# A change to a kernel

A Trainium2 kernel in raw Bass. Each change is traced through the code before it is run; then its result is given, and at the end why.

## The inputs

From the reference program:

~~~python
D_MODEL = 1024
BATCH = 1
SEQ = 256
DEPTH = 2
GRID_W = 64
CTX_LEN = 256
NORM_EPS = 1e-6
RW_HEAD_DIM = 64
RW_DIM = D_MODEL // 2
RW_HEADS = RW_DIM // RW_HEAD_DIM
RW_LORA_W = 32
RW_LORA_A = 32
RW_LORA_G = 96
RW_GN_EPS = 64e-5
RW_COLS = 3 * RW_DIM + 2 * RW_LORA_W + 2 * RW_LORA_A + RW_LORA_G
RW_SPLITS = (RW_DIM, 2 * RW_DIM, 3 * RW_DIM, 3 * RW_DIM + 2 * RW_LORA_W, 3 * RW_DIM + 2 * RW_LORA_W + 2 * RW_LORA_A)
MB_HEAD_DIM = 64
MB_DIM = D_MODEL // 2
MB_HEADS = MB_DIM // MB_HEAD_DIM
MB_GROUPS = 2
MB_STATE = 128
MB_CONV = 5
MB_CHUNK = 128
MB_XBC = MB_DIM + 2 * MB_GROUPS * MB_STATE
MB_COLS = MB_DIM + MB_XBC + 2 * MB_HEADS
MB_SPLITS = (MB_DIM, MB_DIM + MB_XBC)
MIX_IN = RW_COLS + MB_COLS
MIX_OUT = RW_DIM + MB_DIM
NA_HEAD_DIM = 64
NA_HEADS = D_MODEL // NA_HEAD_DIM
NA_KH = 8
NA_KW = 16
NA_QB = 16
NA_KB = 32
D_FF = 2816
N_EXPERTS = 8
TOP_K = 2
CONV_WIDTH = 3
D_CONV = 512
N_DIFF_HEADS = 4
DIFF_QK_DIM = 64
DIFF_V_DIM = 128
N_FOURIER_GROUPS = 8
def setup_inputs(seed=0):
    out = dict(first_inputs(seed))
    for name, value in second_inputs(seed + 1).items():
        if name != "x":
            out[name + "_2"] = value
    return out
def setup_inputs(seed=0):
    import zlib
    import numpy as np
    out = dict(_drawn_inputs(seed))
    spreads = {}
    factors = {'rw_w_up': 5.039,
     'rw_k_k': 2.896,
     'rw_k_a': 2.956,
     'rw_gn_w': 5.097,
     'rw_gn_b': 19.76,
     'mb_conv_b': 4.258,
     'mb_d': 4.603,
     'mb_norm_w': 2.811,
     'na_rpb': 27.257,
     'moe_router_b': 17.977,
     'ctx_2': 3.707,
     'ada_b_2': 5.807,
     'lambda_qk_2': 8.0,
     'subln_g_2': 8.0}
    for name, (base, spread) in spreads.items():
        noise = np.random.default_rng([zlib.crc32(name.encode()), seed]).standard_normal(out[name].shape)
        drawn = base * np.exp(spread * noise) if base else spread * noise
        out[name] = jnp.asarray(drawn.astype(out[name].dtype))
    for name, factor in factors.items():
        out[name] = (out[name] * factor).astype(out[name].dtype)
    return out
~~~

## The kernel

This version passes the check below. Parts that the changes do not touch are left out, as marked.

~~~python
import math
from contextlib import ExitStack
import numpy as np
import concourse.bass as bass
from concourse import mybir
F32 = mybir.dt.float32
ALU = mybir.AluOpType
ACT = mybir.ActivationFunctionType
AX = mybir.AxisListType
P = 128
D = 1024
KT = D // P
TC = 256
TL = 256
T = TC + TL
NCH = T // P
# ... lines 17 to 20 left out
HD = 64
# ... lines 22 to 69 left out
CONSTS = [("ident", 128), ("mean", 128), ("head", 128), ("upper", 128), ("upper_in", 128),
# ... lines 71 to 82 left out
def constants():
# ... lines 84 to 86 left out
    c["ident"] = i == t
    c["mean"] = np.full((P, P), 1.0 / D)
    c["ones"] = np.ones((P, P))
    c["count"] = np.broadcast_to(t, (P, P))
    c["one"] = np.broadcast_to(np.arange(64) == 31, (P, 64))
    c["head"] = i // HD == t // HD
    c["heads"] = i % 32 == 16 * (t // HD)
# ... lines 94 to 104 left out
    n = np.arange(TL)
    ang = 2 * np.pi * ((n[:, None] * n[None, :]) % TL) / TL
    norm = 1 / math.sqrt(TL * P)
    c["dft_c"] = (norm * np.cos(ang)).reshape(2, P, TL).transpose(1, 0, 2).reshape(P, 512)
    c["dft_s"] = (-norm * np.sin(ang)).reshape(2, P, TL).transpose(1, 0, 2).reshape(P, 512)
# ... lines 110 to 127 left out
    c["first"] = np.broadcast_to((b < a).reshape(1, 64), (P, 64))
    return np.ascontiguousarray(
        np.concatenate([np.asarray(c[n], np.float32) for n, _ in CONSTS], 1))
def plan_slots(w):
# ... lines 132 to 145 left out
    add("mix_out", w["mix_w_out"][0], 0, KT, by(0, D))
# ... lines 147 to 150 left out
    add("ffn2", w["ffn_w2"][0], 0, FT, by(0, D, P))
    add("qkv", w["na_w_qkv"][0], 0, KT, by(0, 3 * D))
    add("na_out", w["na_w_out"][0], 0, KT, by(0, D))
# ... lines 154 to 156 left out
    add("out2", w["w_out_mix_2"][0], 0, KT, by(0, D))
# ... lines 158 to 164 left out
    add("fourier", w["w_out_fourier_2"][0], 0, KT, by(0, D))
# ... lines 166 to 172 left out
    def did(self, engine, *names):
        self.count[engine] = self.count.get(engine, 0) + 1
        for name in names:
            assert (engine, name) not in self.values, (engine, name)
            self.values[engine, name] = self.count[engine]
        return 1
    def at(self, engine, name):
        return 1 if self.known is None else self.known[engine, name]
# ... lines 181 to 187 left out
def build(nc, w, out, counts, stop="end"):
    did, at, now = counts.did, counts.at, counts.now
    PE, AC, VE, GP = "tensor", "scalar", "vector", "gpsimd"
    PEM, ACM, VEM = "tensor, experts", "scalar, experts", "vector, experts"
    slots, first = plan_slots(w)
    with ExitStack() as ctx:
# ... lines 194 to 198 left out
        def cut(t, start, *dims):
            n = int(np.prod(dims))
            ap = t[:, start:start + n]
            if len(dims) == 2:
                ap = ap.rearrange("p (a b) -> p a b", a=dims[0])
            if len(dims) == 3:
                ap = ap.rearrange("p (a b c) -> p a b c", a=dims[0], b=dims[1])
            if len(dims) == 4:
                ap = ap.rearrange("p (a b c d) -> p a b c d", a=dims[0], b=dims[1], c=dims[2])
            return ap
        consts, cols, rows = sb("consts", NCONST), sb("cols", NCOL), sb("rows", NROW)
        h_t, a_t, mix_t = sb("h", KT * T), sb("a", KT * T), sb("mix", KT * T)
        hT, aT, mix = (cut(t, 0, KT, T) for t in (h_t, a_t, mix_t))
# ... lines 212 to 218 left out
        bank = [ctx.enter_context(nc.psum_tensor(f"bank{b}", [P, 512], F32))[:, :] for b in range(8)]
# ... lines 220 to 227 left out
        ident = const("ident")
# ... lines 229 to 233 left out
        pe_done, act_done, vec_done = sem("pe_done"), sem("act_done"), sem("vec_done")
# ... lines 235 to 282 left out
        gate, bonus = cut(a_t, 0, 4, T), cut(a_t, 2048, 4, T)
# ... lines 284 to 311 left out
        xs, us = take("mix", 2, P), take("mix", 2, P)
        stt_ = take("mix", 2, P)
        state = take("mix", 8, P)
        G = cut(arena, 0, FT, T)
        sg = [tmpA, tmpB]
        chunk = [cut(arena, FT * T + 1024 * i, 4, 256) for i in range(CHUNKS)]
        sums = [cut(mix_t, 512 * ((i + 4) % SUMS), 2, 256) for i in range(SUMS)]
        later_rows = arena[:, 15360:15872]
        ROWS_BANK, TURNED_BANK = 6, 7
        q1 = cut(arena, 0, KT, TL)
        k1 = cut(mix_t, 0, KT, T)
        v1 = cut(arena, 2048, NCH, D)
        rb = cut(arena, 6144, 16, 6 * GRID_W)
        prt = [arena[:, 12288 + T * i:12288 + T * i + T] for i in range(7)] + [tmpA]
# ... lines 326 to 332 stand in the diff
        gT = cut(arena, 2880, 2, GROUPS_OF, PART)
        yp, pgt = cut(arena, 5184, GROUPS_OF, 256), cut(arena, 5952, GROUPS_OF, 256)
        pm, pgw = cut(arena, 6720, 2, CAP), cut(arena, 6912, GROUPS_OF, 2, P)
        sgm = [cut(arena, 7680 + PART * i, PART) for i in range(2)]
        atok = cut(arena, 8384, 2, D)
        m_slots = [ring_t[:, MCOLS * i:MCOLS * i + MCOLS] for i in range(12)]
        m_slots += [arena[:, 13056 + MCOLS * i:13056 + MCOLS * i + MCOLS] for i in range(2)]
        UP_BANKS = ((0, 1, 2, 3, 4, 5), (6, 7, 0, 1, 2, 3))
        Y_BANKS = (6, 7, 5)
        lg, gates, ge, rank, chosen = (cut(small, 16 * i, 2, NE) for i in range(5))
        cmp_, cm2 = cut(small, 80, 2, NE, NE), cut(small, 208, 2, NE, NE)
        mx, sm = small[:, 336:338], small[:, 338:340]
        place = cut(small, 340, 2, NE)
        over, order = small[:, 356:372], small[:, 372:388]
# ... lines 347 to 349 left out
        gb = cut(arena, 0, 4, TL)
        gc = cut(arena, 1024, 4, TL)
        vp = cut(arena, 2048, 4, TL + 2)
        q2, k2 = cut(arena, 3080, 4, TL), cut(arena, 4104, 4, T)
# ... lines 354 to 357 left out
        DIFF_UNITS = [(hd, qt) for hd in range(4) for qt in range(2)]
        neg2, sum2, rec2 = (cut(small, 300 + 16 * i, 8, 2) for i in range(3))
        ratio2, ss2, scale2 = (small[:, 348 + 8 * i:356 + 8 * i] for i in range(3))
        rt = cut(arena, 12296, 2, TL)
# ... lines 362 to 364 left out
        G2 = cut(arena, 0, F2T, TL)
# ... lines 366 to 375 left out
        def _(sy):
# ... lines 377 to 414 left out
            while s < len(slots):
# ... lines 416 to 436 left out
                if s == first["ffn"]:
# ... lines 438 to 442 left out
                    sy.wait_ge(pe_done, at(PE, ("yr turned", 3)))
# ... lines 444 to 454 left out
                if s == first["moe"]:
# ... lines 456 to 460 left out
                    def block_in(e, expert):
                        one = bass.ds(expert, 1)
                        for i in range(ITEMS):
# ... lines 464 to 470 left out
                            else:
# ... lines 472 to 474 left out
                                dst = dst[:, 0:D]
# ... lines 476 to 498 left out
        def _(pe):
# ... lines 500 to 517 left out
            def keep_busy(n):
                for _ in range(n):
                    mm(bank[7][:, 0:256], ident, const("cs128", 256), start=True, stop=True,
                       skip_group_check=True)
# ... lines 522 to 544 left out
            def ada_tiles(k, ws, first_k, last_k):
                for t in range(4):
                    i = mm(bank[7][32 * t:32 * t + 2, :], csil[:, 0, k, :], ws[:, 512 * t:512 * t + 512],
                           start=first_k, stop=last_k, skip_group_check=True)
                return i
            def ada_turned(r):
                pe.wait_ge(act_done, at(AC, ("ada rows", r)))
                pick = ident[0:98, :].rearrange("p (t c) -> p t c", c=32)[:, :, 0:2]
                for q in range(4):
                    i = mm(bank[6][:, 8 * q:8 * q + 8], ada_rows[:, q * P:q * P + P], pick,
                           start=True, stop=True, skip_group_check=True)
                i.then_inc(pe_done, did(PE, ("ada turned", r)))
# ... lines 557 to 573 left out
            for half in range(2):
                s = first["zg"] + half
                ws = full(s)
                for c in range(NCH):
                    for k in range(KT):
                        if half == 0 and c == 0:
                            normed(0, k)
                        i = mm(bank[2 + c][:, half * 256:half * 256 + 256], aT[:, k, c * P:c * P + P],
                               ws[:, k, :], start=(k == 0), stop=(k == KT - 1),
                               skip_group_check=True)
# ... lines 584 to 586 left out
            for c in range(NCH):
                for k in range(KT):
                    i = mm(bank[6][:, 16 * c:16 * c + 16], aT[:, k, c * P:c * P + P], ws[:, k, :],
                           start=(k == 0), stop=(k == KT - 1), skip_group_check=True)
# ... lines 591 to 593 left out
            def turned(name, src, b, sources=4):
                for m in range(sources):
                    i = nc.tensor.transpose(bank[b][:, m * P:m * P + P], src(m), ident)
                i.then_inc(pe_done, did(PE, name))
            def rkv_tile(n, ks=range(KT)):
                s, m = first["rkv"] + n // 2, 96 if RKV[n] == 13 else P
                ws = full(s)
                for k in ks:
                    i = mm(bank[RKV_BANK[n]][0:m, :], ws[:, k, n % 2 * P:n % 2 * P + m], aT[:, k, :],
                           start=(k == 0), stop=(k == KT - 1), skip_group_check=True)
                if k == KT - 1:
                    i.then_inc(pe_done, did(PE, ("rkv", n), *([("slot", s)] if n % 2 else [])))
            def turned_x(c):
                turned(("xt", c), lambda m: xb[:, m, c * P:c * P + P], 2 + c % 2)
            def turned_b(c):
                turned(("bt", c), lambda m: xb[:, 4 + m, c * P:c * P + P], 4 + c % 2, 2)
# ... lines 610 to 618 left out
            for g in range(2):
                for c in range(NCH):
                    cs_ = slice(c * P, c * P + P)
                    i = mm(bank[g][:, c * P:c * P + P], xb[:, 4 + g, cs_], xb[:, 6 + g, cs_],
                           start=True, stop=True, skip_group_check=True)
# ... lines 624 to 641 left out
            for d in range(2):
                for step in range(NCH):
# ... lines 644 to 673 left out
                    if step:
                        for g in range(2):
                            i = mm(bank[3][:, 256 * g:256 * g + 256], xb[:, 6 + g, cs_],
                                   st_m[:, 256 * g:256 * g + 256], start=True, stop=True,
                                   skip_group_check=True)
                        i.then_inc(pe_done, did(PE, ("y off", u)))
                    pe.wait_ge(vec_done, at(VE, ("mt", u)))
                    for h in range(8):
                        i = mm(bank[2][:, h * HD:h * HD + HD], mt[:, h, :],
                               xdt[:, c, h * HD:h * HD + HD], start=True, stop=True,
                               skip_group_check=True)
                    i.then_inc(pe_done, did(PE, ("y diag", u)))
                    pe.wait_ge(vec_done, at(VE, ("xd2", u)))
                    for g in range(2):
                        i = mm(bank[4][:, 256 * g:256 * g + 256], bt[:, c, g * P:g * P + P],
                               xd2[:, 256 * g:256 * g + 256], start=True, stop=True,
                               skip_group_check=True)
# ... lines 691 to 728 left out
            for j in range(4):
                turned(("ym turned", j), lambda m: ym[:, m, j * P:j * P + P], LATE_BANKS[0][j])
            pe.wait_ge(act_done, at(AC, ("ic", 1, 3)))
            pe.wait_ge(vec_done, at(VE, ("shift", 13)))
            for c in range(NCH):
                turned(("vt", c), lambda m: v_[:, m, c * P:c * P + P], LATE_BANKS[1][c])
# ... lines 735 to 758 left out
            def by_token(u):
                pe.wait_ge(vec_done, at(VE, ("kh", u)))
                for m in range(4):
                    i = nc.tensor.transpose(bank[5][:, m * P:m * P + P],
                                            (bh if m < 2 else kh)[:, m % 2, :], ident)
                i.then_inc(pe_done, did(PE, ("bkt", u)))
            def grams(u):
                pe.wait_ge(act_done, at(AC, ("bkt", u)))
                pe.wait_ge(vec_done, at(VE, ("ar r", u)))
                for jj in range(2):
                    for banks, src in (((6, 1), bh), ((0, 5), kh)):
                        for q in range(2):
                            hp = slice(64 * q, 64 * q + 64)
                            i = mm(bank[banks[q]][:, 256 * jj:256 * jj + 256], src[hp, jj, :],
                                   ar[u % 2][hp, jj, :], start=True, stop=True, skip_group_check=True)
                i.then_inc(pe_done, did(PE, ("grams", u)))
            def grams_a(u):
                pe.wait_ge(vec_done, at(VE, ("bb", u, 1)))
                for jj in range(2):
                    for q in range(2):
                        hp = slice(64 * q, 64 * q + 64)
                        i = mm(bank[(6, 1)[q]][:, P * jj:P * jj + P], ar[u % 2][hp, jj, 0:P],
                               bh[hp, jj, :], start=True, stop=True, skip_group_check=True)
                i.then_inc(pe_done, did(PE, ("A", u)))
            def two(b, o, lhs, rhs):
                for m in range(2):
                    i = mm(bank[b][:, o + P * m:o + P * m + P], lhs[:, m, :], rhs[:, m, :],
                           start=True, stop=True, skip_group_check=True)
# ... lines 787 to 799 left out
            def bridge(u, lv, p):
                if p == 0:
                    pe.wait_ge(vec_done, at(VE, ("bm", u, lv)))
                pe.wait_ge(vec_done, at(VE, (("T8 turned", u, p), ("Tm turned", u, 0, p), ("Tm", u, 1, p))[lv]))
# ... lines 804 to 814 left out
            for u, (d, c, pg) in enumerate(UNITS):
# ... lines 816 to 819 left out
                for p in range(2):
                    pe.wait_ge(act_done, at(AC, ("E2", u, p)))
                    grown("T2", u, p, half_of(ED, 1, p, 0), 0)
                    pe.wait_ge(vec_done, at(VE, ("E2 turned", u, p)))
                    squared("E4", u, p, 1)
                for p in range(2):
# ... lines 826 to 828 left out
                    pe.wait_ge(vec_done, at(VE, ("E4 turned", u, p)))
# ... lines 830 to 845 left out
                for jj in range(2):
                    mm(bank[0][:, P * jj:P * jj + P], ar[u % 2][:, jj, 0:P],
                       sin_[u % 2][:, jj, :], start=True, stop=False,
                       skip_group_check=True)
                    for q in range(2):
                        h = 4 * pg + 2 * jj + q
                        i = mm(bank[0][:, P * jj + HD * q:P * jj + HD * q + HD],
                               kb[u % 2][:, 2 * q + jj, 0:P],
                               vt[:, c, h * HD:h * HD + HD],
                               start=False, stop=True, skip_group_check=True)
# ... lines 856 to 868 left out
                for jj in range(2):
                    mm(bank[5][:, P * jj:P * jj + P], ar[u % 2][:, jj, P:2 * P],
                       sin_[u % 2][:, jj, :], start=(jj == 0), stop=False, skip_group_check=True)
                    for q in range(2):
                        h = 4 * pg + 2 * jj + q
                        mm(bank[5][:, P * jj + HD * q:P * jj + HD * q + HD],
                           kb[u % 2][:, 2 * q + jj, P:2 * P], vt[:, c, h * HD:h * HD + HD],
                           start=False, stop=False, skip_group_check=True)
# ... lines 877 to 879 left out
                for jj in range(2):
                    for q in range(2):
                        i = mm(bank[0][:, P * jj + HD * q:P * jj + HD * q + HD],
                               half_of(TD, 0, q, 1)[:, jj, :], xs[:, jj, HD * q:HD * q + HD],
                               start=True, stop=True, skip_group_check=True)
# ... lines 885 to 888 left out
                for jj in range(2):
                    j = 2 * pg + jj
                    mm(bank[6][:, P * jj:P * jj + P], bkt[u % 2][:, jj, :], us[:, jj, :],
                       start=True, stop=False, skip_group_check=True)
                    i = mm(bank[6][:, P * jj:P * jj + P], bkt[u % 2][:, 2 + jj, :],
                           vt[:, c, j * P:j * P + P], start=False, stop=True,
                           skip_group_check=True)
                i.then_inc(pe_done, did(PE, ("s", u)))
                for jj in range(2):
                    for q in range(2):
                        i = mm(bank[5][:, P * jj + HD * q:P * jj + HD * q + HD],
                               bb[u % 2][:, 2 * q + jj, P:2 * P], us[:, jj, HD * q:HD * q + HD],
                               start=False, stop=True, skip_group_check=True)
                i.then_inc(pe_done, did(PE, ("y", u)))
            def mix_part(j, ks):
                sl = first["mix_out"] + j // 2
                ws = full(sl)
                for k in ks:
# ... lines 907 to 909 left out
                    i = mm(bank[MIX_BANKS[j % 5]], ws[:, k, j % 2 * P:j % 2 * P + P], src,
                           start=(k == 4), stop=(k == 3), skip_group_check=True)
# ... lines 912 to 916 left out
            for j in range(4):
                if j >= 2:
                    pe.wait_ge(act_done, at(AC, ("gn", j - 2)))
                turned(("yr turned", j), lambda m: yt[:, m, j * P:j * P + P], 5 + j % 2)
# ... lines 921 to 928 left out
            def sum_up(g):
                for q in QUADS_OF[g]:
# ... lines 931 to 933 left out
                    for t in range(4):
                        n = 4 * q + t
                        pe.wait_ge(vec_done, at(VE, ("chunk", 2 * n + 1)))
                        i = mm(bank[ROWS_BANK][32 * t:32 * t + 32, :], const("one", 64)[:, 31 - m:63 - m],
                               sums[n % SUMS].rearrange("p s n -> p (s n)"), start=(m == 0), stop=(m == 5),
                               skip_group_check=True)
                    i.then_inc(pe_done, did(PE, ("summed", q)))
            def turn_later(g):
                if g in LAYER_AT:
# ... lines 943 to 946 left out
                    turned(("later", of), lambda m: later_rows[:, m * P:m * P + P], TURNED_BANK)
# ... lines 948 to 989 left out
            for half in range(4):
                s = first["qkv"] + 8 + half
                ws = full(s)
                for c in range(NCH):
                    if n >= 2:
                        pe.wait_ge(act_done, at(AC, ("v1", n - 2)))
# ... lines 996 to 998 left out
                    i.then_inc(pe_done, did(PE, ("v1", n), *([("slot", s)] if c == 3 else [])))
                    n += 1
            pe.wait_ge(act_done, at(AC, ("v1", 15)))
            pe.wait_ge(act_done, at(AC, ("k1", 7)))
            def scores(u):
                j, qt = NA_UNITS[u]
                for q in range(2):
                    hp = slice(64 * q, 64 * q + 64)
                    if u >= 2:
                        pe.wait_ge(act_done, at(AC, ("exp1", u - 2, q)))
                    i = mm(bank[2 * (u % 2) + q], q1[hp, j, qt * P:qt * P + P], k1[hp, j, :],
                           start=True, stop=True)
                i.then_inc(pe_done, did(PE, ("s1", u)))
            def weights_turned(u):
                for q in range(2):
                    pe.wait_ge(act_done, at(AC, ("exp1", u, q)))
                    if u:
                        pe.wait_ge(act_done, at(AC, ("pt1", u - 1, q)))
# ... lines 1017 to 1038 stand in the diff
                if u + 1 < n_units:
                    scores(u + 1)
# ... lines 1041 to 1051 stand in the diff
                add_tile("norm mean", 13, k, hT[:, k, CTX], 2)
            def beside(j):
                square_in(3, LAT, j)
                if j == 1:
                    squares_in(13, CTX)
            product("na out", first["na_out"], 4, o1, slice(0, TL), [4, 5],
                    lambda j: pe.wait_ge(vec_done, at(VE, ("na res", j))), then=beside)
            per = at(PEM, ("per", "moe"))
            counts.count[PEM] = per
            mm(bank[7][:, 0:8], const("ones"), const("count", 8), start=True, stop=True
               ).then_inc(pe_moe, per)
            pe.wait_ge(router_in, 16)
            ws = router_w
            for c in range(2):
                for k in range(KT):
                    if c == 0:
                        normed(3, k)
                    i = mm(bank[1][:, 8 * c:8 * c + 8], aT[:, k, TC + c * P:TC + c * P + P],
                           ws[:, k, :], start=(k == 0), stop=(k == KT - 1), skip_group_check=True)
            i.then_inc(pe_done, did(PE, "router"))
            for n in range(4):
                c, f0 = n // 2, 4 * (n % 2)
                for m in range(4):
                    i = nc.tensor.transpose(bank[2 + n][:, m * P:m * P + P],
                                            aT[:, f0 + m, TC + c * P:TC + c * P + P], ident)
                i.then_inc(pe_done, did(PE, ("atok", n)))
            pe.wait_ge(vec_done, at(VE, "chosen"))
            mm(bank[6][:, 0:8], const("upper"), chosen[:, 0, :], start=True, stop=True,
               skip_group_check=True)
            mm(bank[6][:, 8:16], const("upper"), chosen[:, 1, :], start=True, stop=False,
               skip_group_check=True)
            mm(bank[6][:, 8:16], const("ones"), chosen[:, 0, :], start=False, stop=True,
               skip_group_check=True)
            for c in range(2):
                i = mm(bank[6][:, 16:24], const("ones"), chosen[:, c, :], start=(c == 0),
                       stop=(c == 1), skip_group_check=True)
# ... lines 1088 to 1091 left out
            def gather():
                for g in range(GROUPS_OF):
                    for c in range(2):
                        for q in range(4):
                            i = mm(bank[4 * (g // 2)][32 * q:32 * q + 32, 256 * (g % 2):256 * (g % 2) + 256],
                                   pm[:, c, 32 * g:32 * g + 32], by_tile(atok[:, c, :], q),
                                   start=(c == 0), stop=(c == 1), skip_group_check=True)
                return i
            def outputs_back():
                for half in range(2):
                    for g in range(GROUPS_OF):
                        for q in range(4):
                            tq = slice(32 * q, 32 * q + 32)
                            i = mm(bank[q][:, 256 * half:256 * half + 256], yp[tq, g, P * half:P * half + P],
                                   pgt[tq, g, :], start=(g == 0), stop=(g == GROUPS_OF - 1),
                                   skip_group_check=True)
# ... lines 1108 to 1111 left out
            def expert_block(e, mark):
# ... lines 1113 to 1123 left out
                for p in range(2):
                    for k in range(KT):
                        ws = [landed(16 * p + 2 * k + i) for i in range(2)]
                        for g in range(GROUPS_OF):
# ... lines 1128 to 1134 left out
                            for i_ in range(2):
                                b = bank[UP_BANKS[p][2 * g + i_]]
                                for t in range(4):
                                    i = mm(b[32 * t:32 * t + 32, 0:PART], ac_[:, g, 32 * k:32 * k + 32],
                                           by_tile(ws[i_], t), start=(k == 0),
                                           stop=(k == KT - 1), skip_group_check=True)
# ... lines 1141 to 1144 left out
                for n, (p, c) in enumerate(DOWN):
                    ws = landed(32 + n)
                    for g in range(GROUPS_OF):
# ... lines 1148 to 1152 left out
                        for q in range(4):
                            i = mm(bank[Y_BANKS[g]][32 * q:32 * q + 32, 0:256],
                                   gT[:, p, g, 32 * c:32 * c + 32],
                                   ws[:, 256 * q:256 * q + 256], start=(n == 0),
                                   stop=(n == len(DOWN) - 1), skip_group_check=True)
# ... lines 1158 to 1162 left out
                    if n == 14:
                        of_vec(("h", KT - 1))
                        of_vec("Pg")
                        for g in range(GROUPS_OF):
                            for c in range(2):
                                i = nc.tensor.transpose(bank[1 + g // 2][:, 256 * (g % 2) + c * P:
                                                                         256 * (g % 2) + c * P + P],
                                                        pgw[:, g, c, :], ident)
                        i.then_inc(pe_moe, mark(PEM, "gates turned"))
# ... lines 1172 to 1187 left out
            def context_keys(j):
                ws = full(first["kv2"] + j // 2)
                o = 256 * (j % 2)
                for k in range(KT):
                    i = mm(bank[6 + j // 2][:, o:o + 256], ws[:, k, j % 2 * P:j % 2 * P + P], aT[:, k, CTX],
                           start=(k == 0), stop=(k == KT - 1), skip_group_check=True)
                if j % 2:
                    i.then_inc(pe_done, did(PE, ("k2 ctx", j // 2)))
            def context_values(c):
                for half in range(2):
                    ws = full(first["kv2"] + 2 + half)
                    for k in range(KT):
                        i = mm(bank[5 - c][:, 256 * half:256 * half + 256], aT[:, k, c * P:c * P + P],
                               ws[:, k, :], start=(k == 0), stop=(k == KT - 1), skip_group_check=True)
# ... lines 1202 to 1211 left out
            def turn(n):
# ... lines 1213 to 1216 left out
                mm(bank[6 + n % 2][:, 0:TL], const("turn"), src, start=True, stop=True
                   ).then_inc(pe_done, did(PE, ("turn", n)))
            for j in range(4):
# ... lines 1220 to 1223 left out
                for k in range(KT):
                    if j == 0:
                        normed(5, k)
                    i = mm(bank[2 + j % 2][:, 0:TL], ws[:, k, j % 2 * P:j % 2 * P + P], aT[:, k, LAT],
# ... lines 1228 to 1245 left out
            def scores2(w_):
                hd, qt = DIFF_UNITS[w_]
                for cp in range(2):
# ... lines 1249 to 1251 left out
                    i = mm(bank[2 * (w_ % 2) + cp], q2[hp, hd, qt * P:qt * P + P], k2[hp, hd, :],
                           start=True, stop=True)
                i.then_inc(pe_done, did(PE, ("s2", w_)))
            def weights_turned2(w_):
# ... lines 1256 to 1258 left out
                turned(("pt2", w_), lambda m: pd[:, w_ % 2, m * P:m * P + P], 4 + w_ % 2)
            def values2(w_):
                hd, qt = DIFF_UNITS[w_]
# ... lines 1262 to 1265 left out
                for m in range(NCH):
                    i = mm(bank[6 + w_ % 2][:, o:o + P], pt2[:, w_ % 2, m, :], v2[:, m, hd * P:hd * P + P],
                           start=(m == 0), stop=(m == NCH - 1), skip_group_check=True)
# ... lines 1269 to 1278 left out
            for i in range(2):
                pe.wait_ge(vec_done, at(VE, ("o2 scaled", i)))
                turned(("o2 turned", i), lambda m: o2[:, 4 * i + m, :], i)
# ... lines 1282 to 1292 left out
            def mlp(i, st):
# ... lines 1294 to 1300 left out
                for n in range(KT):
                    if n >= 2:
                        pe.wait_ge(vec_done, at(VE, (("mlp", i), n - 2)))
                    for half in range(2):
                        s = first["mlp2", i, n, half]
                        ws = full(s)
                        for k in range(16):
                            j = mm(bank[4 + n % 2][:, 0:TL], ws[:, k, :], G2[:, 16 * half + k, :],
# ... lines 1309 to 1321 left out
            for c in range(2):
                for g in range(0, KT, 2):
                    if n >= 2:
                        pe.wait_ge(act_done, at(AC, ("fab", n - 2)))
                    for m in range(2):
                        if c == 0:
                            normed(9, g + m)
                        i = mm(bank[2 + n % 2][:, 256 * m:256 * m + 256],
                               aT[:, g + m, TC + c * P:TC + c * P + P], const("cs128", 256),
                               start=True, stop=True, skip_group_check=True)
# ... lines 1332 to 1334 left out
            dft = (cut(const("dft_c", 512), 0, 2, TL), cut(const("dft_s", 512), 0, 2, TL))
            for g in range(KT):
                if g >= 2:
                    pe.wait_ge(act_done, at(AC, ("fm", g - 2)))
                for c in range(2):
                    for part in range(2):
                        i = mm(bank[4 + g % 2][:, 0:TL], fab[:, c, g, part * P:part * P + P],
# ... lines 1342 to 1347 left out
        def _(ac):
# ... lines 1349 to 1481 left out
            for j in range(4):
                ac.wait_ge(pe_done, at(PE, ("ym turned", j)))
# ... lines 1484 to 1533 left out
            for j in range(4):
                ac.wait_ge(pe_done, at(PE, ("yr turned", j)))
# ... lines 1536 to 1580 left out
            for n in range(16):
                ac.wait_ge(pe_done, at(PE, ("v1", n)))
# ... lines 1583 to 1615 left out
            act(small[:, 700:701], ident[:, 0:1], ACT.Copy).then_inc(ac_moe, per)
# ... lines 1617 to 1687 left out
            ac.wait_ge(pe_done, at(PE, ("o2 turned", 0)))
# ... lines 1689 to 1728 left out
        def _(ve):
            V = nc.vector
            def wide(ap, *shape):
                return ap.broadcast_to([P, *shape])
# ... lines 1733 to 1759 left out
            def op(name, ins):
                ins.then_inc(vec_done, did(VE, name))
                ve.wait_ge(vec_done, now(VE))
# ... lines 1763 to 1772 left out
            def ada_out(r):
                ve.wait_ge(pe_done, at(PE, ("ada turned", r)))
# ... lines 1775 to 1888 left out
            for d in range(2):
# ... lines 1890 to 1897 left out
                for step in range(NCH):
# ... lines 1899 to 1921 left out
                    V.tensor_tensor(cut(xd2, 0, 8, HD), cut(xdt[:, c, :], 0, 8, HD),
                                    wide(dcs[:, :, None], 8, HD), ALU.mult
# ... lines 1924 to 1933 left out
                    if step:
                        if step == 1 and d == 0:
                            ve.wait_ge(act_done, at(AC, "ecs"))
                        op(("off", u), V.tensor_tensor(
                            cut(dec_t, 0, 8, HD), cut(bank[3], 0, 8, HD),
                            wide(ecs[:, c, d, :][:, :, None], 8, HD), ALU.mult))
                        op(("y2", u), V.tensor_tensor(ym[:, c, :], ym[:, c, :], dec_t[:, 0:512], ALU.add))
                        op(("st", u), V.tensor_tensor(cut(st_m, 0, 8, HD), cut(st_m, 0, 8, HD),
                                                      wide(etot[:, :, None], 8, HD), ALU.mult))
# ... lines 1943 to 1953 left out
            for c in range(NCH):
                op(("dx", c), V.tensor_tensor(cut(tmp[:, c, :], 0, 8, HD), cut(xt[:, c, :], 0, 8, HD),
                                              wide(row("mb_d", 8)[:, :, None], 8, HD), ALU.mult))
# ... lines 1957 to 1991 left out
            V.tensor_tensor(flat, flat, wide(small[:, 416:424][:, :, None], 8, 256), ALU.mult
# ... lines 1993 to 2032 left out
            def masked(u, q):
                m_t = const("lower" if UNITS[u][0] else "upper", 256)
                ve.wait_ge(pe_done, at(PE, ("grams", u)))
                for name, b, dst in (("bb", (6, 1)[q], bb), ("kb", (0, 5)[q], kb)):
                    V.tensor_tensor(dst[u % 2][:, 2 * q:2 * q + 2, :], cut(bank[b], 0, 2, 256),
                                    wide(m_t[:, None, :], 2, 256), ALU.mult
                                    ).then_inc(vec_done, did(VE, (name, u, q)))
            def masked_a(u, q):
                m_a = const("upper" if UNITS[u][0] else "lower")
                ve.wait_ge(pe_done, at(PE, ("A", u)))
                V.tensor_tensor(dm[u % 2][:, 2 * q:2 * q + 2, :], cut(bank[(6, 1)[q]], 0, 2, P),
                                wide(m_a[:, None, :], 2, P), ALU.mult
                                ).then_inc(vec_done, did(VE, ("dm", u, q)))
            diag = wide(const("diag16")[:, None, None, :], 2, 2, P)
            eye = wide(ident[:, None, None, :], 2, 2, P)
# ... lines 2048 to 2061 left out
            def power_turned(name, u, p, i):
                ve.wait_ge(act_done, at(AC, (name, u, p)))
                V.transpose(ED[i][:, p, 256:512], ED[i][:, p, 0:256]
                            ).then_inc(vec_done, did(VE, (name + " turned", u, p)))
# ... lines 2066 to 2080 left out
            def bridge_mask(u, lv):
                off = wide(const(("off32", "off64", "off128")[lv])[:, None, :], 4, P)
# ... lines 2083 to 2095 left out
            for u, (d, c, pg) in enumerate(UNITS):
# ... lines 2097 to 2111 left out
                for p in range(2):
                    grown("T8", u, p, 0, at(VE, ("T4", u, p)))
                    inverse_turned(("T8 turned", u, p), u, p, 1, at(VE, ("T8", u, p)))
# ... lines 2115 to 2118 left out
                for p in range(2):
                    merged(u, 0, p, at(VE, ("T8", u, p)))
                    inverse_turned(("Tm turned", u, 0, p), u, p, 0, at(VE, ("Tm", u, 0, p)))
                if not last:
                    masked(u + 1, 1)
                for p in range(2):
                    merged(u, 1, p, at(VE, ("Tm turned", u, 0, p)))
# ... lines 2126 to 2153 left out
            yh = yt.rearrange("p c (h n) -> p (c h) n", n=HD)
            sq = cut(arena, 11328, 32, HD)
            m_, v_h, rt_ = small[:, 32:64], small[:, 64:96], small[:, 96:128]
            op("yr sum", V.tensor_reduce(m_, yh, AX.X, ALU.add))
            op("yr mean", V.tensor_scalar(m_, m_, 1.0 / HD, None, ALU.mult))
            op("yr centre", V.tensor_tensor(yh, yh, wide(m_[:, :, None], 32, HD), ALU.subtract))
            op("yr sq", V.tensor_tensor(sq, yh, yh, ALU.mult))
            op("yr ss", V.tensor_reduce(v_h, sq, AX.X, ALU.add))
            op("yr var", V.tensor_scalar(v_h, v_h, 1.0 / HD, GN_EPS, ALU.mult, ALU.add))
            ve.wait_ge(act_done, at(AC, "yr root"))
            op("yr rstd", V.reciprocal(m_, rt_))
            op("yr norm", V.tensor_tensor(yh, yh, wide(m_[:, :, None], 32, HD), ALU.mult))
# ... lines 2166 to 2197 left out
            op("rb 0", V.tensor_tensor(flat, flat, wide(const("win", 64)[:, None, :], 96, 64), ALU.mult))
            op("rb", V.tensor_tensor(flat, flat, wide(const("out_win", 64)[:, None, :], 96, 64), ALU.add))
            def maxima(u):
                j, qt = NA_UNITS[u]
                i0 = (2 - 2 * qt) * GRID_W
                ve.wait_ge(pe_done, at(PE, ("s1", u)))
                for q in range(2):
                    s_lat = bank[2 * (u % 2) + q][:, LAT]
                    V.tensor_tensor(s_lat, s_lat, rb[:, 2 * j + q, i0:i0 + TL], ALU.add
                                    ).then_inc(vec_done, did(VE, ("s lat", u, q)))
                ve.wait_ge(vec_done, now(VE))
                for q in range(2):
                    V.tensor_reduce(negmax[:, u, q:q + 1], bank[2 * (u % 2) + q], AX.X, ALU.max,
# ... lines 2211 to 2225 stand in the diff
                if u + 1 < n_units:
                    maxima(u + 1)
                ve.wait_ge(act_done, at(AC, ("exp1", u, 1)))
# ... lines 2229 to 2239 stand in the diff
                residual("na res", j, bank[4 + j % 2][:, 0:TL], (0, 1, 2), (1,))
                if j == 3:
                    variance(13, CTX)
                if j == 4:
                    scaled(13, CTX)
            norm(3, LAT)
            ve.wait_ge(pe_done, at(PE, "router"))
            op("lg", V.tensor_tensor(lg, cut(bank[1], 0, 2, NE),
                                     wide(row("moe_router_b", 8)[:, None, :], 2, NE), ALU.add))
            for c in range(2):
                a, b = lg[:, c, :][:, :, None], lg[:, c, :][:, None, :]
                V.tensor_tensor(cmp_[:, c], wide(b, NE, NE), wide(a, NE, NE), ALU.is_gt
                                ).then_inc(vec_done, did(VE, ("gt", c)))
                op(("eq", c), V.tensor_tensor(cm2[:, c], wide(b, NE, NE), wide(a, NE, NE), ALU.is_equal))
# ... lines 2254 to 2258 left out
            op("lg max", V.tensor_tensor(ge, lg, wide(mx[:, :, None], 2, NE), ALU.subtract))
# ... lines 2260 to 2264 left out
            op("gates", V.tensor_tensor(gates, gates, wide(mx[:, :, None], 2, NE), ALU.mult))
# ... lines 2266 to 2290 left out
            for i in range(2):
                op(("order part", i), V.tensor_tensor(cmp_[:, i], cut(const("first", 64), 0, NE, NE),
                                                      wide(over[:, None, NE * i:NE * i + NE], NE, NE), ALU.mult))
# ... lines 2294 to 2306 left out
            for c in range(2):
                op(("posb", c, 0), V.tensor_tensor(
                    w_pick, which, wide(place_past[:, c].rearrange("p m e -> p (m e)")[:, None, :], EXTRA, 16),
                    ALU.mult))
                op(("posb", c), V.tensor_reduce(posb[:, c, NE:NE + EXTRA], w_pick, AX.X, ALU.add))
                op(("gateb", c, 0), V.tensor_tensor(
                    pick4, which4, wide(gates[:, c, :][:, None, None, :], EXTRA, 2, NE), ALU.mult))
                op(("gateb", c), V.tensor_reduce(gateb[:, c, NE:NE + EXTRA], w_pick, AX.X, ALU.add))
            op("info 0", V.tensor_copy(info[:, 0:14], const("count", 14)))
            op("expert 0", V.tensor_tensor(pick4, which4, wide(const("count", 8)[:, None, None, :], EXTRA, 2, NE),
# ... lines 2317 to 2326 left out
            with ve.Fori(0, blocks) as e:
# ... lines 2328 to 2338 left out
                of_pe_last("gates turned")
                for g in range(GROUPS_OF):
                    slots_ = const("count", CAP)[:, 32 * g:32 * g + 32]
                    for c in range(2):
                        V.tensor_scalar(cut(pgw[:, g, c, :], 0, 4, 32), wide(slots_[:, None, :], 4, 32),
# ... lines 2344 to 2370 left out
            V.memset(vp[:, :, TL + 1:TL + 2], 0.0).then_inc(vec_done, did(VE, "vp edge 1"))
# ... lines 2372 to 2374 left out
            def rope(n):
                src = k2[:, n, LAT] if n < 4 else q2[:, n - 4, :]
                ve.wait_ge(pe_done, at(PE, ("turn", n)))
                V.tensor_tensor(rt[:, n % 2, :], bank[6 + n % 2][:, 0:TL], const("sin", 256), ALU.mult
# ... lines 2379 to 2384 left out
            op("gc v", V.tensor_tensor(vp[:, :, 1:TL + 1], vp[:, :, 1:TL + 1], gc, ALU.mult))
            for j in range(4):
                dst = mix[:, j, LAT]
                op(("conv2", j, 0), V.tensor_scalar(dst, vp[:, j, 0:TL], col("conv_w_2", j), None, ALU.mult))
                for tap in (1, 2):
                    op(("conv2", j, tap), V.scalar_tensor_tensor(dst, vp[:, j, tap:tap + TL],
# ... lines 2391 to 2427 left out
            for i in range(2):
                V.tensor_tensor(o2[:, 4 * i:4 * i + 4, :], cut(bank[6 + i], 0, 4, P),
                                wide(scale2[:, i::2][:, :, None], 4, P), ALU.mult
                                ).then_inc(vec_done, did(VE, ("o2 scaled", i)))
            ve.wait_ge(pe_done, at(PE, ("o2 turned", 1)))
            V.tensor_scalar(mix[:, 4:8, TC + P:T], cut(bank[1], 0, 4, P), col("subln_g_2", 0), None, ALU.mult
                            ).then_inc(vec_done, did(VE, "o_attn"))
            def add_scaled(name, j, src, gate):
                op((name, j, "gated"), V.tensor_scalar(tmpA[:, 0:TL], src, mod(*gate, j, 1), None, ALU.mult))
                op((name, j), V.scalar_tensor_tensor(hT[:, j, LAT], hT[:, j, LAT], ALPHA, tmpA[:, 0:TL],
                                                     ALU.mult, ALU.add))
            def outwards(name, st, gate):
                for j in range(KT):
                    ve.wait_ge(pe_done, at(PE, (name, j)))
                    add_scaled(name, j, bank[2 + j % 2][:, 0:TL], gate)
                norm(st, LAT)
            def mlp(i, st):
                norm(st, LAT)
                for j in range(F2T):
                    ve.wait_ge(pe_done, at(PE, (("mlp1", i), j)))
                    x_ = bank[2 + j % 2][:, 0:TL]
# ... lines 2449 to 2453 left out
                for j in range(KT):
                    ve.wait_ge(pe_done, at(PE, (("mlp", i), j)))
                    add_scaled(("mlp", i), j, bank[4 + j % 2][:, 0:TL], (1, i, 5))
# ... lines 2457 to 2475 left out
def broadcast_rows(inputs):
    parts = [inputs[name].reshape(-1) for name, _ in ROWS]
    return np.ascontiguousarray(np.broadcast_to(np.concatenate(parts), (P, NROW)))
# ... lines 2479 to 2483 left out
def program(new_core, arrays):
    known, values = None, {}
    while known != values:
# ... lines 2487 to 2490 left out
        out = nc.dram_tensor("out", (D, TL), F32, kind="ExternalOutput").ap()
# ... lines 2492 to 2495 left out
def kernel(**inputs):
# ... lines 2497 to 2505 left out
    arrays["w0row"] = np.ascontiguousarray(np.broadcast_to(inputs["rw_w0"].reshape(-1), (P, 2 * RW)))
# ... lines 2507 to 2512 left out
~~~

## The check

Each version is built for the chip and then run in the instruction-level simulator with its race detector on. The run must end, and the outputs must be finite and agree with the reference within bounds. A version can fail by a data race, a semaphore race, a deadlock, NaN or inf, wrong values, a read of memory that it has not written, or a refusal by the build. The simulator fills memory that was never written with NaN and refuses most reads of bytes that still belong to an earlier tile.

## Change 1, to the kernel above

~~~diff
--- before.py
+++ after.py
@@ -326,7 +326,7 @@
         pr = [prt[0:2], prt[2:4]]
         pt = [[cut(t, 0, NCH, P) for t in prt[i:i + 2]] for i in (4, 6)]
         negmax, esum, rsum = (cut(small, 32 * i, 16, 2) for i in range(3))
-        otok, o1 = cut(a_t, 0, 2, D), cut(a_t, 2048, KT, TL)
+        rspread, o1 = a_t[:, 0:256], cut(a_t, 2048, KT, TL)
         NA_UNITS = [(j, qt) for j in range(KT) for qt in range(2)]
         ac_ = cut(arena, 0, GROUPS_OF, 256)
         hid = cut(arena, 768, 2, GROUPS_OF, PART)
@@ -1017,22 +1017,22 @@
                     turned(("pt1", u, q), lambda m: pr[u % 2][q][:, m * P:m * P + P], 4 + q)
             def values(u):
                 j, qt = NA_UNITS[u]
-                if u:
-                    pe.wait_ge(vec_done, at(VE, ("otok", u - 1)))
+                o = P * (u % 2)
+                if u >= 2:
+                    pe.wait_ge(vec_done, at(VE, ("o1", u - 2)))
+                pe.wait_ge(vec_done, at(VE, ("r1", u)))
+                for q in range(2):
+                    i = mm(bank[7][HD * q:HD * q + HD, o:o + P], rsum[:, u, q:q + 1].broadcast_to([P, HD]), ident,
+                           start=True, stop=True, skip_group_check=True)
+                i.then_inc(pe_done, did(PE, ("r1 spread", u)))
                 for q in range(2):
                     pe.wait_ge(act_done, at(AC, ("pt1", u, q)))
-                    hd, o = 2 * j + q, 128 * (u % 2) + 64 * q
-                    for m in range(NCH):
-                        i = mm(bank[6][:, o:o + HD], pt[u % 2][q][:, m, :], v1[:, m, hd * HD:hd * HD + HD],
-                               start=(m == 0), stop=(m == NCH - 1), skip_group_check=True)
+                for m in range(NCH):
+                    for q in range(2):
+                        hd = 2 * j + q
+                        i = mm(bank[6][HD * q:HD * q + HD, o:o + P], v1[:, m, hd * HD:hd * HD + HD],
+                               pt[u % 2][q][:, m, :], start=(m == 0), stop=(m == NCH - 1), skip_group_check=True)
                 i.then_inc(pe_done, did(PE, ("o1", u)))
-            def outputs_turned(u):
-                j, qt = NA_UNITS[u]
-                pe.wait_ge(vec_done, at(VE, ("otok", u)))
-                if u:
-                    pe.wait_ge(vec_done, at(VE, ("o1", u - 1)))
-                nc.tensor.transpose(bank[7][:, P * (u % 4):P * (u % 4) + P], otok[:, qt, j * P:j * P + P],
-                                    ident).then_inc(pe_done, did(PE, ("o1 turned", u)))
             n_units = len(NA_UNITS)
             scores(0)
             for u in range(n_units):
@@ -1041,11 +1041,7 @@
                 weights_turned(u)
                 if u >= 1:
                     values(u - 1)
-                if u >= 2:
-                    outputs_turned(u - 2)
             values(n_units - 1)
-            outputs_turned(n_units - 2)
-            outputs_turned(n_units - 1)
             pe.wait_ge(vec_done, at(VE, ("o1", n_units - 1)))
             pe.wait_ge(ctx2_in, 16)
             for k in range(KT):
@@ -2211,15 +2207,12 @@
                                     negate=True).then_inc(vec_done, did(VE, ("m1", u, q)))
             def output(u):
                 j, qt = NA_UNITS[u]
+                o = P * (u % 2)
+                ve.wait_ge(pe_done, at(PE, ("r1 spread", u)))
+                op(("r1 out", u), V.tensor_copy(rspread[:, o:o + P], bank[7][:, o:o + P]))
                 ve.wait_ge(pe_done, at(PE, ("o1", u)))
-                V.tensor_tensor(cut(otok[:, qt, :], j * P, 2, HD), cut(bank[6], 128 * (u % 2), 2, HD),
-                                wide(rsum[:, u, :][:, :, None], 2, HD), ALU.mult
-                                ).then_inc(vec_done, did(VE, ("otok", u)))
-            def output_turned(u):
-                j, qt = NA_UNITS[u]
-                ve.wait_ge(pe_done, at(PE, ("o1 turned", u)))
-                V.tensor_copy(o1[:, j, qt * P:qt * P + P], bank[7][:, P * (u % 4):P * (u % 4) + P]
-                              ).then_inc(vec_done, did(VE, ("o1", u)))
+                V.tensor_tensor(o1[:, j, qt * P:qt * P + P], bank[6][:, o:o + P], rspread[:, o:o + P], ALU.mult
+                                ).then_inc(vec_done, did(VE, ("o1", u)))
             n_units = len(NA_UNITS)
             maxima(0)
             for u in range(n_units):
@@ -2229,11 +2222,7 @@
                 op(("r1", u), V.reciprocal(rsum[:, u, :], esum[:, u, :]))
                 if u >= 1:
                     output(u - 1)
-                if u >= 2:
-                    output_turned(u - 2)
             output(n_units - 1)
-            output_turned(n_units - 2)
-            output_turned(n_units - 1)
             centre(13, CTX)
             for j in range(KT):
                 ve.wait_ge(pe_done, at(PE, ("na out", j)))
~~~

### Trace

1. The diff, hunk by hunk.
 - `otok` (a_t 0:2048) goes; `rspread = a_t[:, 0:256]` takes its start, and `o1` stays at a_t 2048.
 - PE `values(u)`: the wait on VE `("otok", u - 1)` becomes VE `("o1", u - 2)`. A wait on `("r1", u)` and two matmuls into bank 7 columns o:o+128 (o = 128·(u%2)) are new, with mark `("r1 spread", u)`. The PV product is swapped so that head dimensions lie on partitions, in bank 6 columns o:o+128. `outputs_turned` goes.
 - The PE loop loses its calls to `outputs_turned`.
 - VE `output(u)`: copies bank 7 half o to `rspread`, then multiplies bank 6 half o by it into `o1`. `output_turned` goes.
 - The VE loop loses its calls to `output_turned`.

2. Does the swapped product give the old values? The stationary operand is `v1[:, m, hd*HD:hd*HD + HD]`, [128 keys, 64]. The moving operand is `pt[u % 2][q][:, m, :]`, [128 keys, 128 queries]. The output is [64 dims, 128 queries] on partitions 64q to 64q+63. The old transpose of `otok[:, qt, j*P:j*P+P]` put dimension 64q+d on partition 64q+d, so the layout in `o1[:, j, qt*P:...]` agrees.

3. Is the reciprocal spread right? The stationary operand is `rsum[:, u, q:q+1]` broadcast to [128, 64], and the moving one is `ident`. out[d, n] = sum over query p of r[p]·I[p, n] = r[n], on the 64 partitions of head q. This is the factor that query n of head q needs. The step-0 operand is an ordinary element step along the partition; the outputs start at partitions 0 and 64, which are column tile starts. `rsum` is written by `op(("r1", u), V.reciprocal(...))`, and PE waits for it.

4. Do the interleaved groups spoil each other's accumulation bits? For m=0 the order is q=0 start, q=1 start, then m=1 to 3 without start. The Trainium skill's page "PSUM — Partial Sum Buffer" says that a starting matmul clears bits over the whole bank, but only on the 32-partition quadrants it writes. q=0 writes quadrants 0 and 1, q=1 quadrants 2 and 3. The groups are independent. The start for unit u also clears the bits of the other half, which holds the finished unit u-1; its data stays. Values close.

5. Can the new waits hang? VE trip u runs `maxima(u+1)`, the wait on exp1(u,1), r1(u), then output(u-1). PE trip u runs scores(u+1), weights_turned(u), values(u-1).
 - u=0: PE does scores(1), weights_turned(0). VE does r1(0).
 - u=1: PE values(0) needs r1(0), already due. VE output(0) needs `r1 spread` 0 and PE `o1` 0.
 - u=8: PE values(7) needs r1(7) from VE trip 7 and VE o1(5) from VE trip 6.
 - Last: values(15) needs r1(15) and o1(13). VE output(15) follows.
 Each wait points backward, so no cycle appears. VE `("o1", u)` is still made, and the printed wait on `("o1", n_units - 1)` is met.

6. `rspread` on VE: r1 out(u) is wrapped in `op`, which waits for its own count before the multiply reads it. Its next writer in that half is r1 out(u+2). Between them stand r1(u+2) and r1 out(u+1), each an `op` whose `now(VE)` wait covers the earlier multiply. Columns 0:256 do not reach `o1` at 2048. This closes.

7. Same-bytes reuse of the banks: spread(u) overwrites half o of bank 7, last read by r1 out(u-2). That read precedes VE o1(u-2), for which PE waits. Bank 6 half o was last read by that multiply itself. For equal halves the order holds.

8. What of the other half of the same bank? The removed lines waited on `("otok", u - 1)` before writing bank 6 and on `("o1", u - 1)` before writing bank 7, although those tiles rotated over halves and quarters. The new wait reaches only u-2. Take u=5:
 - PE `values(5)` waits for VE o1(3) and r1(5), then writes bank 7 columns 128:256 on all four quadrants. Next, with pt1(5), it writes bank 6 columns 128:256.
 - VE trip 5 is maxima(6), r1(5), then output(4): a read of bank 7 columns 0:128, then a read of bank 6 columns 0:128, on all partitions.
 - r1(5) comes before output(4) on VE, so it does not order those reads. o1(3) belongs to trip 4 and does not either.

9. Does an indirect chain order them? PE reaches values(5) in trip 6, after scores(6+1) and weights_turned(6). scores(7) waits for exp1(5, q). weights_turned(6) waits for exp1(6, q) and pt1(5, q). exp1(6) needs the maxima m1(6), which VE makes in trip 5 before r1(5) and output(4). m1(7), which would follow output(4), is first needed through exp1(7), in PE trip 7. The ACT lines for exp1 and pt1 are left out; the printed dependencies give them nothing from VE after r1(5). VE output(4) waits for PE o1(4), which orders it after values(4) but not before values(5). So the PE writes for unit 5 and the VE reads for unit 4 are unordered in both banks.

10. Do disjoint columns excuse it? The PSUM page says that two engines on one bank × quadrant collide even at disjoint columns, with an error and wrong reads, and that PSUM should be guarded by bank and quadrant rather than by address. Both accesses cover every quadrant, so the partition split between heads does not help. The pattern starts with values(1) against output(0): values(1) has no o1 wait at all, and r1(1) precedes output(0).

11. Weighing: values, layout, accumulation bits, bounds and wait cycles close. The open item is banks 6 and 7, where TensorE writes one half while VectorE may read the other, on nearly every unit. ACT's waits are unprinted, and intervening work may separate the two in time, which leaves some doubt. The forecast is a PSUM bank conflict reported as a race.

Verdict before the run: it fails with a data race (chance of passing: 14 in 100).

### Result

The version failed with a data race.

~~~text
PsumBankConflict: PSUM bank conflict (core 0): PE WRITE(bank7) and the earlier DVE READ(bank7) both use PSUM bank 7, partitions 0-31, and nothing orders them: the earlier instruction is DVE instruction #2125 and engine PE is only synchronized with DVE instructions through #2124.
Prior Instruction I-21150 : DVE TensorCopy wait:S[pe_done]>=777 out=[dt.float32@a_set:[[4096, 128], [1, 128]]] in=[dt.float32@bank7_set:[[512, 128], [1, 128]]]  update:S[vec_done]++1
Current Instruction I-5657 :  PE Matmult wait:S[vec_done]>=2124 out=[dt.float32@bank7_set+128:[[512, 64], [1, 128]]] in=[dt.float32@consts_set:[[4484, 128], [1, 128]], dt.float32@small_set+66:[[800, 128], [0, 64]]] start_tensor_calc=True stop_tensor_calc=True tile_size=(128, 64) tile_position=(0, 0) 
~~~

## Trying a fix

Step 10 found this: `small_set+66` is `rsum` of unit 1, so PE's bank-7 write belongs to `values(1)`. Its wait, 2124, is r1(1); the DVE read #2125 is r1 out(0). Every `values(u)` must wait for o1(u-1), covering banks 6 and 7.

~~~diff
--- before.py
+++ after.py
@@ -1019,6 +1019,6 @@
                 j, qt = NA_UNITS[u]
                 o = P * (u % 2)
-                if u >= 2:
-                    pe.wait_ge(vec_done, at(VE, ("o1", u - 2)))
+                if u:
+                    pe.wait_ge(vec_done, at(VE, ("o1", u - 1)))
                 pe.wait_ge(vec_done, at(VE, ("r1", u)))
                 for q in range(2):
~~~

VectorE's o1(u-1) follows its reads of bank 7 and bank 6 for that unit, so one wait orders both before the writes of unit u. No cycle appears: `output(u - 1)` needs only `values(u - 1)`, which TensorE issues a trip before `values(u)`. No mark or space is added. The remaining risk is a fault hidden behind the first conflict, such as the reuse of `rspread` by left-out lines after the last unit. Chance of passing: 88 in 100.

The patched version passed the check.

The run confirms the order in the simulator; the patched version was not run on a chip. The patch cures the fault. The cause's "must wait for o1(u-1)" is too strong for bank 7, whose reader is r1 out(u-1); the first matmuls of `values(u)` give up their overlap with the bank-6 multiply. "Needs only `values(u - 1)`" leaves out that `output(u - 1)` also stands behind `maxima(u + 1)` and exp1(u, 1).

## Why change 1 failed

The rule that decides the case is that two engines must be kept apart by bank and 32-partition quadrant, not by address, as the Trainium skill's page "PSUM — Partial Sum Buffer" states. Before the change, the waits on `("otok", u - 1)` for bank 6 and on `("o1", u - 1)` for bank 7 kept it.

A chip can be harmed: the page measured a TensorE write against a VectorE read, at disjoint columns too, giving `PSUM_COLLISION` and wrong reads when they overlap. This kernel's overlap on a chip is not run.

The trace in hindsight. The forecast was right. Steps 8 and 10 decided it; step 10 named `values(1)` against `output(0)`, the reported pair on bank 7. Step 9 leaned on left-out ACT lines for exp1 and pt1; the result settles that no indirect chain orders the pair for unit 1, and for later units this stays likely. The trace also named bank 6: the message does not reach it, so that fault is likely and not run by itself. The patched version does not have it, since `("o1", u - 1)` now precedes both the spread and the PV matmuls. The passing run also supports the closings of steps 2 to 4 on layout, spread and accumulation bits, in the simulator.

To carry over. When a change to double-buffering within a PSUM bank moves a wait from unit u-1 to u-2, check that the other engine's last access to any column of that bank on the same quadrants is still ordered, starting with unit 1, where a guard such as `if u >= 2:` skips the wait.
